# A change to a kernel

A Trainium2 kernel in Tile. Each change is traced through the code before it is run; then its result is given, and at the end why.

## The inputs

From the reference program:

~~~python
D_MODEL = 1024
BATCH = 1
SEQ = 256
DEPTH = 1
CHUNK = 64
HG_HEADS = 8
HG_DK = 64
HG_DV = 64
HG_WIDTH = HG_HEADS * HG_DK
CONV_WIDTH = 512
CONV_K = 3
N_BRANCH = 2
PEER_HEADS = 8
PEER_NKEYS = 128
PEER_N = PEER_NKEYS * PEER_NKEYS
PEER_QDIM = 256
PEER_HALF = PEER_QDIM // 2
PEER_TOPK = 16
PEER_BLOCK = 128
EPS = 1e-6
IN_SPLITS = [HG_WIDTH] * 4 + [CONV_WIDTH] * 3 + [N_BRANCH * D_MODEL]
IN_COLS = sum(IN_SPLITS)
DEPTH_2 = 2
HEAD_DIM = 64
SB_HEADS = 8
SB_WIDTH = SB_HEADS * HEAD_DIM
POOL_WINDOWS = (2, 4, 8, 16)
POOL_WIDTH = D_MODEL // 2
POOL_GROUP = POOL_WIDTH // len(POOL_WINDOWS)
EVEN_IN = 3 * SB_WIDTH + POOL_WIDTH
EVEN_MIX = SB_WIDTH + POOL_WIDTH
MOBA_HEADS = D_MODEL // HEAD_DIM
MOBA_WIDTH = MOBA_HEADS * HEAD_DIM
MOBA_BLOCK = 256
MOBA_TOPK = 3
MOBA_QCHUNK = 16
Q_BLOCK = 128
D_FF = 2816
N_EVEN = (DEPTH_2 + 1) // 2
N_ODD = DEPTH_2 // 2
RMS_EPS = 1e-6
_drawn_inputs = setup_inputs
def setup_inputs(seed=0):
    out = dict(first_inputs(seed))
    for name, value in second_inputs(seed + 1).items():
        if name != "x":
            out[name + "_2"] = value
    return out
def setup_inputs(seed=0):
    import zlib
    import numpy as np
    out = dict(_drawn_inputs(seed))
    spreads = {}
    factors = {'hg_lb_logits': 3.942, 'hg_out_norm_g': 3.575, 'norm_ffn_g': 2.842}
    for name, (base, spread) in spreads.items():
        noise = np.random.default_rng([zlib.crc32(name.encode()), seed]).standard_normal(out[name].shape)
        drawn = base * np.exp(spread * noise) if base else spread * noise
        out[name] = __import__('jax').numpy.asarray(drawn.astype(out[name].dtype))
    for name, factor in factors.items():
        out[name] = (out[name] * factor).astype(out[name].dtype)
    return out
~~~

## The kernel

This version passes the check below. Parts that the changes do not touch are left out, as marked.

~~~python
from contextlib import ExitStack
import numpy as np
import concourse.bacc as bacc
import concourse.bass as bass
import concourse.tile as tile
from concourse import mybir
from concourse.bass_utils import run_bass_kernel_spmd
F32 = mybir.dt.float32
F32R = mybir.dt.float32r
I32 = mybir.dt.int32
U32 = mybir.dt.uint32
U8 = mybir.dt.uint8
AF = mybir.ActivationFunctionType
# ... lines 14 to 20 stand in the diff
KD = D // P
EPS = 1e-6
CB = 8
LEVELS = (4, 8, 16, 32)
BASE = 4
# ... lines 26 to 33 stand in the diff
GAINS = ("norm_mix_g", "norm_ffn_g", "norm_ffn1_2_0", "norm_mix_2_0", "norm_ffn2_2_0",
         "norm_ffn1_2_1", "norm_mix_2_1", "norm_ffn2_2_1", "norm_final_2", "norm_final_g")
VCOLS = {n: i * KD for i, n in enumerate(GAINS)}
_c = len(GAINS) * KD
for _n, _w in (("lb", 8), ("hg_g", 4), ("conv", 12), ("pscale", 4)):
# ... lines 39 to 41 left out
class Net:
    def __init__(self, tc, A, out):
        self.tc, self.nc, self.A, self.out = tc, tc.nc, A, out
        self.order = []
        self.raws, self.his, self.los = {}, {}, {}
        self.c = -1
# ... lines 48 to 56 stand in the diff
            return
        self.raws[i] = self.rawp.tile([P, CB * P], F32, name="raw")
        self.nc.sync.dma_start(self.raws[i], self.A["w"][i])
    def split_hi(self, i):
        if i in self.his or i >= NCHUNK:
            return
        self.load_chunk(i)
        self.his[i] = self.hip.tile([P, CB * P], F32R, name="whi")
        self.nc.scalar.copy(self.his[i], self.raws[i])
    def split_lo(self, i):
# ... lines 67 to 73 stand in the diff
            self.pre(c)
        for i in range(c, c + self.NHI):
            self.split_hi(i)
            self.split_lo(i - 1 if c else i)
        for i in range(c + self.NHI, c + self.NLO + self.NRAW):
# ... lines 79 to 86 stand in the diff
            while s[2] > 0:
                cost = next(s[0], "end")
                if cost == "end":
                    self.sides.remove(s)
                    break
# ... lines 92 to 97 left out
    def hook(self, c, fn):
        self.hooks.append((c, fn))
    def side(self, g, n=1):
        self.sides.append([g, n, 0])
    def drain_sides(self):
        for s in self.sides:
            for _ in s[0]:
                pass
        self.sides = []
# ... lines 107 to 120 left out
        mm(out, wh, xh, start=start, stop=False, skip_group_check=True)
        mm(out, wh, xl, start=False, stop=False, skip_group_check=True)
        mm(out, wl, xh, start=False, stop=stop, skip_group_check=True)
    def pair(self, specs, xh=None, xl=None, nk=KD, pool=None):
        xh = self.xh if xh is None else xh
        xl = self.xl if xl is None else xl
        ps = (pool or self.acc).tile([P, 2, T], F32, name="acc" if pool is None else "sm")
# ... lines 128 to 132 left out
    def tokmajor(self, name, m):
        mm = self.nc.tensor.matmul
        pss = [self.acc.tile([P, 512], F32, name="acc") for _ in range(2)]
        for k in range(KD):
            wh, wl = self.blk(name, k, m, 4)
            for t in range(2):
                xh = self.xh[:, k, t * P:(t + 1) * P]
# ... lines 140 to 144 left out
    def units(self, us):
        for mm, ev in us:
# ... lines 147 to 149 left out
            self.waiting.append(lambda ps=ps, ev=ev: ev(ps))
            if self.norm_pending and self.c - self.first_c < 4:
                continue
            if self.norm_pending:
# ... lines 154 to 156 left out
                def step():
# ... lines 158 to 167 left out
        self.waiting = []
# ... lines 169 to 177 left out
    def stat_k(self, k):
# ... lines 179 to 186 left out
        elif k == 0:
            self.ssum = self.sqp.tile([P, T], F32, name="ssum", bufs=1)
            nc.scalar.activation(self.ssum, xk, AF.Square)
        else:
            sq = self.sqp.tile([P, T], F32, name="sq")
            nc.scalar.activation(sq, xk, AF.Square)
            nc.gpsimd.tensor_tensor(self.ssum, self.ssum, sq, op=ALU.add)
    def rsqrt_a(self, v, w, scale, mul=None):
# ... lines 195 to 197 left out
        nc.vector.tensor_scalar(a, v, scale, EPS if mul is None else 0.0, op0=ALU.mult, op1=ALU.add)
# ... lines 199 to 213 left out
        ps = self.sm.tile([P, 512], F32, name="sm")
# ... lines 215 to 239 left out
    def norm_bcast(self):
        nc = self.nc
        ps = self.sm.tile([P, 2, T], F32, name="sm")
# ... lines 243 to 248 left out
        if self.Rc1 is not None:
            r1 = self.sqp.tile([P, T], F32, name="r1", bufs=1)
            nc.vector.tensor_copy(r1, ps[:, 1, :])
            def rescale():
                for k in range(KD):
                    nc.vector.scalar_tensor_tensor(self.x[:, k, :], self.x[:, k, :], self.gmid[:, k:k + 1],
                                                   r1, op0=ALU.mult, op1=ALU.mult)
# ... lines 256 to 258 left out
        self.nc.vector.tensor_tensor(out, ps, self.R2, op=ALU.mult)
    def split(self, hi, lo, src):
        self.nc.scalar.copy(hi, src)
        self.nc.vector.tensor_tensor(lo, src, hi, op=ALU.subtract)
# ... lines 263 to 283 left out
    def finish_last(self, i, alpha):
        nc = self.nc
        V, S = nc.vector, nc.scalar
# ... lines 287 to 297 left out
        self.last = [self.sqp.tile([P, T], F32, name=n, bufs=1) for n in ("r1", "R")]
# ... lines 299 to 304 left out
    def final(self):
        nc = self.nc
        V, S, G, mm = nc.vector, nc.scalar, nc.gpsimd, nc.tensor.matmul
        ps = self.sm.tile([P, 512], F32, name="sm")
# ... lines 309 to 314 left out
        ps = self.sm.tile([P, 2, T], F32, name="sm")
        self.bcast(ps[:, 0, :], r)
        R = self.sqp.tile([P, T], F32, name="R", bufs=1)
        V.tensor_copy(R, ps[:, 0, :])
        for i in range(4):
            s = slice(2 * i, 2 * i + 2)
            if i < 3:
                V.tensor_tensor(self.x[:, s, :], self.x[:, s, :],
                                R[:, None, :].to_broadcast([P, 2, T]), op=ALU.mult)
            else:
                for k in (6, 7):
                    G.tensor_tensor(self.x[:, k, :], self.x[:, k, :], R, op=ALU.mult)
            o = self.out[2 * i * P:(2 * i + 2) * P, :].rearrange("(k p) t -> p k t", p=P)
            (nc.sync if i < 3 else nc.scalar).dma_start(o, self.x[:, s, :])
    def out_tail(self, name, ks, sl, first, alpha, gcol):
        for i in range(KD // 2):
            for j, k in enumerate(ks):
                for m in (2 * i, 2 * i + 1):
                    self.acc_mm(name, k, m, sl(k), first and j == 0, j == len(ks) - 1)
            self.finish(i, alpha, gcol)
    def run(self, first=0, last=99):
        nc, tc = self.nc, self.tc
        pool = tc.tile_pool
        with pool(name="base", bufs=1) as base, pool(name="sqp", bufs=2) as self.sqp, \
                pool(name="small", bufs=2) as self.small, \
# ... lines 340 to 346 stand in the diff
            self.x = base.tile([P, KD, T], F32, name="x")
            self.xh = base.tile([P, KD, T], F32R, name="xh")
            self.xl = base.tile([P, KD, T], F32R, name="xl")
            self.vec = base.tile([P, NV], F32, name="vec")
# ... lines 351 to 357 stand in the diff
            for i in range(self.NRAW):
                if i > 2:
                    self.load_chunk(i)
                    continue
                self.raws[i] = self.rawp.tile([P, CB * P], F32, name="raw")
                for j in range(2):
                    if i < 2:
                        k = slice(4 * i + 2 * j, 4 * i + 2 * j + 2)
# ... lines 366 to 372 stand in the diff
            nc.vector.memset(self.hsel, 0.0)
            nc.vector.memset(self.hsel[0:64, 0:1], 1.0)
            nc.vector.memset(self.hsel[64:128, 1:2], 1.0)
            for i in range(self.NHI):
                if i > 2:
                    self.split_hi(i)
                    continue
                self.his[i] = self.hip.tile([P, CB * P], F32R, name="whi")
                self.los[i] = self.lop.tile([P, CB * P], F32R, name="wlo")
                for j in range(2):
                    if i < 2:
                        for k in (4 * i + 2 * j, 4 * i + 2 * j + 1):
                            self.norm_k(k, self.gain(GAINS[first]))
                    h = slice(j * hw, j * hw + hw)
                    nc.scalar.copy(self.his[i][:, h], self.raws[i][:, h])
                    nc.vector.tensor_tensor(self.los[i][:, h], self.raws[i][:, h], self.his[i][:, h],
                                            op=ALU.subtract)
            self.norm_pending, self.first_c = True, 1
            for c in range(4):
                for k in (2 * c, 2 * c + 1):
                    self.hook(c, lambda k=k: self.stat_k(k))
            lb = self.lower_bound(base)
            self.hook(4, lambda: next(lb, None))
            self.hook(5, lambda: next(lb, None))
            self.gmid = self.gain("norm_final_g")
            self.gnext = base.tile([P, KD], F32, name="gnext")
            nc.gpsimd.tensor_tensor(self.gnext, self.gmid, self.gain("norm_ffn1_2_0"), op=ALU.mult)
            stages = [
                lambda g: self.mixer1(g), lambda g: self.peer(g),
                lambda g: self.ffn("a0", g), lambda g: self.even(g), lambda g: self.ffn("b0", g),
                lambda g: self.ffn("a1", g), lambda g: self.odd(g), lambda g: self.ffn("b1", g)]
            for i, st in enumerate(stages):
                if i > last:
                    break
                if i < first:
# ... lines 408 to 410 left out
            if last < 90:
                for _ in self.norm_steps():
                    pass
                self.drain_sides()
                for k in range(KD):
                    nc.sync.dma_start(self.out[k * P:(k + 1) * P, :], self.x[:, k, :])
                return
# ... lines 418 to 429 stand in the diff
                self.tc.tile_pool(name="ffa" + tag, bufs=8) as ap:
            ah = {}
            def ev(f, ps):
                gu = wp.tile([P, 2, T], F32, name="gu")
                self.mulR(gu, ps)
# ... lines 435 to 437 left out
                def high():
                    nc.vector.tensor_tensor(s, s, gu[:, 1, :], op=ALU.mult)
                    nc.scalar.copy(hi, s)
                def low():
                    nc.vector.tensor_tensor(lo, s, hi, op=ALU.subtract)
# ... lines 443 to 446 left out
                else:
                    self.hook(self.c + 1, high)
                    self.hook(self.c + 2, low)
            def down(k):
                for m in range(KD):
                    self.acc_mm("down" + tag, k, m, ah[k], k == 0, False)
            tail = 4
            nxt = 0
            for f in range(FF):
# ... lines 456 to 458 left out
                while nxt < min(f - 2, FF - tail - 1) and nxt in ah:
# ... lines 460 to 463 left out
            while nxt < FF - tail:
                down(nxt)
                nxt += 1
            self.out_tail("down" + tag, range(FF - tail, FF), lambda k: ah[k], False, 0.5, gcol)
    def mixer1(self, gcol):
        nc = self.nc
        V, S = nc.vector, nc.scalar
        with self.tc.tile_pool(name="m1", bufs=1) as p1, self.tc.tile_pool(name="m1t", bufs=2) as tp:
            ctx = ExitStack()
            ph = ctx.enter_context(self.tc.tile_pool(name="m1h", bufs=1))
            inner = ExitStack()
            pe = inner.enter_context(self.tc.tile_pool(name="m1e", bufs=2))
            big = lambda n, d=F32, f=4, p=p1: p.tile([P, f, T], d, name=n)
            pr, su, kk, qq = (big(n, p=ph) for n in ("pr", "su", "kk", "qq"))
            v = p1.tile([P, 2, 512], F32, name="v")
            gates = big("gates", F32, 16)
            hg, cbt = big("hg"), big("cb")
            u = p1.tile([P, 4, T + 2], F32, name="u")
# ... lines 482 to 490 stand in the diff
            def ev_f(i, ps):
                s = slice(2 * i, 2 * i + 2)
                self.mulR(pr[:, s, :], ps)
                nc.scalar.activation(pr[:, s, :], pr[:, s, :], AF.Sigmoid)
                yield
                for c in (2 * i, 2 * i + 1):
                    V.tensor_scalar(pr[:, c, :], pr[:, c, :], self.lbt[:, 1, c:c + 1],
                                    self.lbt[:, 0, c:c + 1], op0=ALU.mult, op1=ALU.add)
                yield
                V.tensor_scalar(kk[:, s, :], pr[:, s, :], -1.0, 1.0, op0=ALU.mult, op1=ALU.add)
# ... lines 501 to 506 left out
            def ev_v(ps):
                for t in range(2):
                    nc.scalar.activation(v[:, t, :], ps[t], AF.Copy, scale=self.Rc[:, t:t + 1])
# ... lines 510 to 555 left out
            self.drain_sides()
# ... lines 557 to 576 left out
        nc, V = self.nc, self.nc.vector
# ... lines 578 to 590 left out
    def hgrn(self, ph, qp, E, pr, su, kk, qq, v, masks, oT, hg, late, outs):
        nc = self.nc
        V, S, G, mm = nc.vector, nc.scalar, nc.gpsimd, nc.tensor.matmul
        cols = 4 * T
        flat = lambda t: t.rearrange("p a t -> p (a t)")
# ... lines 596 to 598 left out
        maskf = E[:, 0].rearrange("p a t -> p (a t)")[:, 0:(len(LEVELS) + 1) * P]
# ... lines 600 to 640 left out
        def two_banks(shape):
            return [self.sm.tile(shape, F32, name="sm") for _ in range(2)]
# ... lines 643 to 673 left out
        for li, c in enumerate(levels):
# ... lines 675 to 681 left out
            elif c == 64:
                for t in range(2):
                    ps = two_banks([P, 4, 64])
                    for h in range(8):
                        r = rows_of(qk, h)[:, t * P:(t + 1) * P]
                        mm(ps[h % 2][0:64, h // 2, :], r[:, 0:64], r[:, 64:128], start=True, stop=True,
                           skip_group_check=True)
# ... lines 689 to 692 left out
            else:
                ps = two_banks([P, 4, P])
                for h in range(8):
                    r = rows_of(qk, h)
                    mm(ps[h % 2][:, h // 2, :], r[:, 0:P], r[:, P:T], start=True, stop=True,
                       skip_group_check=True)
# ... lines 699 to 703 left out
            ps = self.sm.tile([P, 512], F32, name="sm")
# ... lines 705 to 713 left out
        ps = self.sm.tile([P, 512], F32, name="sm")
        for t in range(2):
            for i in range(4):
                c = t * 8 + 2 * i
                mm(ps[:, c:c + 2], ssq[:, i, t * P:(t + 1) * P], self.hsel, start=True, stop=True,
                   skip_group_check=True)
# ... lines 720 to 724 left out
        S.copy(rx, r[:, :, None].to_broadcast([P, 16, 64]))
# ... lines 726 to 730 left out
        for h in range(2):
            ps = self.sm.tile([P, 2, T], F32, name="sm")
            for j in range(2):
                for t in range(2):
                    c = t * 8 + 2 * (2 * h + j)
                    mm(ps[:, j, t * P:(t + 1) * P], rx[:, c:c + 2, :].rearrange("p a b -> p (a b)"),
                       self.ident, start=True, stop=True, skip_group_check=True)
            s = slice(2 * h, 2 * h + 2)
            V.tensor_tensor(oT[:, s, :], oT[:, s, :], ps, op=ALU.mult)
            S.copy(yah[:, s, :], oT[:, s, :])
            yield 1.3
            V.tensor_tensor(yal[:, s, :], oT[:, s, :], yah[:, s, :], op=ALU.subtract)
# ... lines 743 to 773 stand in the diff
                def score():
                    p2 = self.sm.tile([P, 2, 2, NKEYS], F32, name="sm")
                    for t in range(2):
# ... lines 777 to 793 stand in the diff
                for k in range(KD):
# ... lines 795 to 826 stand in the diff
                    S.copy(ws[j][0], acts[:, j, :])
            def lo(j):
                if j < NKEYS:
                    V.tensor_tensor(ws[j][1], acts[:, j, :], ws[j][0], op=ALU.subtract)
            def pre(c):
                if c - c0 + 1 not in ws:
# ... lines 833 to 854 stand in the diff
            def tail(i, js):
                for j in js:
                    for m in (2 * i, 2 * i + 1):
                        self.acc_mm("V", j, m, ws[j], j == 0, j == NKEYS - 1)
            n = NKEYS
            for j in range(n - tl):
                for i in range(4):
                    tail(i, [j])
            assert self.ready == n - 1
            self.pre = self.post = None
            self.sqs, gcol = acts[:, 8:24, :].rearrange("p (k c) t -> p k c t", c=2), self.gnext
            tail(0, range(n - 4, n))
            self.finish(0, 1.0, gcol)
            tail(1, range(n - 4, n))
            self.finish(1, 1.0, gcol)
            tail(3, range(n - 4, n - 2))
            tail(2, range(n - 4, n))
# ... lines 872 to 968 stand in the diff
        with self.tc.tile_pool(name="ev", bufs=1) as p1, self.tc.tile_pool(name="evt", bufs=2) as tp:
            big = lambda n, d=F32, f=4: p1.tile([P, f, T], d, name=n)
            v = p1.tile([P, 2, 512], F32, name="v")
            qk = [p1.tile([P, 2, T], F32, name=f"qk{i}") for i in range(4)]
            tri = p1.tile([P, 2, P], F32, name="tri")
            inv = big("inv")
            def consts():
                nc.sync.dma_start(tri, self.A["tri"])
                nc.sync.dma_start(inv, self.A["inv"])
                nc.scalar.preload_act_table_set("natural_log_exp_and_others")
            self.hook(self.c + 4, consts)
            u = p1.tile([P, 4, T + 16], F32, name="u")
            w1, w2 = p1.tile([P, T + 16], F32, name="w1"), p1.tile([P, T + 16], F32, name="w2")
# ... lines 982 to 985 left out
            oh, ol = big("oh", F32R), big("ol", F32R)
# ... lines 987 to 999 left out
            def attn(i):
                zs, ws = [], []
# ... lines 1002 to 1004 left out
                    z = self.sm.tile([P, 512], F32, name="sm")
# ... lines 1006 to 1018 left out
                for j in range(2):
# ... lines 1020 to 1022 left out
                    mm(z[:, T:T + P], tri[:, 0, :], w[:, T:T + P], start=False, stop=True,
                       skip_group_check=True)
# ... lines 1025 to 1028 left out
                o = self.sm.tile([P, 512], F32, name="sm")
# ... lines 1030 to 1040 left out
            def pooling(i):
                for g in (2 * i, 2 * i + 1):
                    src, bufs = u[:, g, :], [w1, w2]
                    for s in range(g + 1):
# ... lines 1045 to 1047 left out
                        src = d
# ... lines 1049 to 1082 left out
            self.drain_sides()
            self.out_tail("ew_out", range(4), sl, False, 1.0, gcol)
    def odd(self, gcol):
        nc = self.nc
        V, S, G, mm = nc.vector, nc.scalar, nc.gpsimd, nc.tensor.matmul
        with self.tc.tile_pool(name="od", bufs=1) as p1, self.tc.tile_pool(name="odt", bufs=2) as tp:
# ... lines 1089 to 1091 left out
            oh, ol = (p1.tile([P, 8, T], F32R, name=n) for n in ("oh", "ol"))
            def consts():
                nc.sync.dma_start(dist, self.A["dist"])
                nc.scalar.preload_act_table_set("natural_log_exp_and_others")
            self.hook(self.c + 4, consts)
            def ev_v(i):
                def f(ps):
                    for t in range(2):
                        S.activation(v[i][:, t, :], ps[t], AF.Copy, scale=self.Rc[:, t:t + 1])
# ... lines 1101 to 1104 left out
            def attn(i):
                ws, sts = [], []
# ... lines 1107 to 1110 left out
                    z = self.sm.tile([P, 512], F32, name="sm")
# ... lines 1112 to 1123 left out
                for w, st in zip(ws, sts):
                    for t, s in sl2:
                        S.activation(w[:, s], w[:, s], AF.Exp, bias=st[:, 2 + t:3 + t], scale=0.125,
                                     accum_out=st[:, 4 + t:5 + t])
# ... lines 1128 to 1135 left out
                    z = self.sm.tile([P, 512], F32, name="sm")
# ... lines 1137 to 1141 left out
                o = self.sm.tile([P, 512], F32, name="sm")
                for j in range(2):
                    h = 2 * i + j
                    w, vv, vs = ws[j], v[h // 8], slice((h % 8) * 64, (h % 8) * 64 + 64)
# ... lines 1146 to 1157 left out
            self.drain_sides()
# ... lines 1159 to 1176 left out
def weights_of(i, order):
    src = sources({n: np.asarray(a) for n, a in i.items()})
    w = np.zeros((NCHUNK, P, CB, P), np.float32)
    for n, (name, k, m) in enumerate(order):
        w[n // CB, :, n % CB, :] = src[name](k, m)
    return w.reshape(NCHUNK, P, CB * P)
def arrays_of(i):
    i = {n: np.asarray(a) for n, a in i.items()}
    A = {"x": np.ascontiguousarray(i["x"][0].T.reshape(KD, P, T).transpose(1, 0, 2))}
    cols = lambda v: np.ascontiguousarray(v.reshape(-1, P).T)
    g = {"norm_mix_g": i["norm_mix_g"][0], "norm_ffn_g": i["norm_ffn_g"][0], "norm_final_g": i["norm_final_g"], "norm_final_2": i["norm_final_2"]}
    for n in ("norm_ffn1_2", "norm_mix_2", "norm_ffn2_2"):
        for l in range(2):
            g[f"{n}_{l}"] = i[n][l]
    vec = np.concatenate([cols(g[n]) for n in GAINS]
                         + [cols(i["hg_lb_logits"][0]), cols(i["hg_lb_logits"][1]), cols(i["hg_out_norm_g"][0])]
                         + [cols(i["conv_w"][0][k]) for k in range(3)]
                         + [cols(i["even_pool_scale_2"][0])], axis=1)
    A["vec"] = np.ascontiguousarray(vec)
    keys = np.stack([i["peer_keys1"][0], i["peer_keys2"][0]], axis=1)
    A["keys"] = np.ascontiguousarray(keys.transpose(3, 0, 1, 2))
    p, c = np.arange(P)[:, None], np.arange(P)[None, :]
# ... lines 1199 to 1206 stand in the diff
    t = np.concatenate([np.broadcast_to(p, (P, P)), np.broadcast_to(p + P, (P, T))], axis=1)
    s = np.concatenate([np.broadcast_to(c, (P, P)), np.broadcast_to(np.arange(T), (P, T))], axis=1)
    A["dist"] = np.where(s <= t, t - s, 1e30).astype(np.float32)
# ... lines 1210 to 1216 stand in the diff
    out = nc.dram_tensor("out_0_dram", (D, T), F32, kind="ExternalOutput").ap()
    E = mybir.EngineType
    with tile.TileContext(nc) as tc, tc.manual_schedule(engines={E.PE, E.DVE, E.Activation, E.SP}):
        net = Net(tc, A, out)
        net.run()
    assert len(net.order) == NBLOCKS
    arrays["w"] = weights_of(inputs, net.order)
    r = run_bass_kernel_spmd(nc, [{"in_" + n: a for n, a in arrays.items()}], core_ids=[0])
    return np.ascontiguousarray(r.results[0]["out_0_dram"].T)[None]
~~~

## The check

Each version is built for the chip and then run in the instruction-level simulator with its race detector on. The run must end, and the outputs must be finite and agree with the reference within bounds. A version can fail by a data race, a semaphore race, a deadlock, NaN or inf, wrong values, a read of memory that it has not written, or a refusal by the build. The simulator fills memory that was never written with NaN and refuses most reads of bytes that still belong to an earlier tile. Tile gives a tile its slot at its first write; tiles of one tag take their slots in the order in which the code first writes them, while other ready work may be reordered; a deadlock over slots is found when the kernel is built. The race detector takes semaphore waits and drains, with what follows from them, as order. Queue order serves between TensorE's matmuls and transposes, except in the row-tile case below; on another engine it does not order a compute instruction's write after an earlier compute instruction's read, whatever the distance. It also counts as data races, when nothing orders them, two engines on one PSUM bank and 32-partition quadrant, reads included; two matmuls from different row tiles of one tiling mode into one bank and quadrant; and two Pool instructions in which different Q7 cores both read or both write the same 16 partitions, the cores being counted from each operand's start partition. A wait on an engine's compute instruction covers its earlier compute instructions. Most reads of SBUF or PSUM bytes last written under another tensor's name are refused, padding included.

## Change 1, to the kernel above

~~~diff
--- before.py
+++ after.py
@@ -14,7 +14,6 @@
 ALU = mybir.AluOpType
 AX = mybir.AxisListType
 PSUM = bass.MemoryType.PSUM
-DRAM = bass.MemoryType.DRAM
 P = 128
 D = 1024
 T = 256
@@ -26,8 +25,8 @@
 NKEYS = 128
 PH = 8
 TOPK = 16
-NZ = 32
-TK = 1.2
+GROUP = 4
+STAGES = 3
 FF = 22
 NBLOCKS = 5220
 NCHUNK = -(-NBLOCKS // CB)
@@ -48,9 +47,9 @@
         self.hooks = []
         self.sides = []
         self.norm_pending, self.norm_wait, self.waiting, self.first_c = False, False, [], None
-        self.nz = 0
         self.sqs = None
         self.pre = self.post = None
+        self.share = False
     NRAW, NHI, NLO = 5, 4, 3
     def load_chunk(self, i):
         if i in self.raws or i >= NCHUNK:
@@ -67,7 +66,8 @@
         if i in self.los or i >= NCHUNK:
             return
         self.los[i] = self.lop.tile([P, CB * P], F32R, name="wlo")
-        self.nc.vector.tensor_tensor(self.los[i], self.raws[i], self.his[i], op=ALU.subtract)
+        e = self.nc.gpsimd if self.share and i % 2 else self.nc.vector
+        e.tensor_tensor(self.los[i], self.raws[i], self.his[i], op=ALU.subtract)
     def boundary(self, c):
         self.c = c
         if self.pre:
@@ -79,8 +79,6 @@
             self.load_chunk(i)
         if self.post:
             self.post(c)
-        if self.nz < NZ and c >= 4:
-            self.zero_fill()
         self.run_hooks(c)
         for s in list(self.sides):
             s[2] += s[1]
@@ -340,7 +338,6 @@
                 pool(name="rawp", bufs=self.NRAW) as self.rawp, \
                 pool(name="hip", bufs=self.NHI) as self.hip, \
                 pool(name="lop", bufs=self.NLO) as self.lop, \
-                pool(name="dram", bufs=1, space=DRAM) as dram, \
                 pool(name="accp", bufs=4, space=PSUM) as self.acc, \
                 pool(name="smp", bufs=4, space=PSUM) as self.sm:
             A = self.A
@@ -351,7 +348,6 @@
             self.ident = base.tile([P, P], F32, name="ident")
             self.ones = base.tile([P, 1], F32, name="ones")
             self.mhalf = base.tile([P, 16], F32, name="mhalf")
-            self.G = dram.tile([NKEYS * NKEYS * T, 1], F32, name="G")
             nc.scalar.dma_start(self.vec, A["vec"])
             nc.scalar.preload_act_table_set("natural_log_exp_and_others")
             hw = CB * P // 2
@@ -366,7 +362,7 @@
                         nc.sync.dma_start(self.x[:, k, :], A["x"][:, k, :])
                     h = slice(j * hw, j * hw + hw)
                     nc.sync.dma_start(self.raws[i][:, h], A["w"][i][:, h])
-            nc.gpsimd.dma_start(self.ident, A["ident"])
+            nc.scalar.dma_start(self.ident, A["ident"])
             nc.vector.memset(self.ones, 1.0)
             nc.vector.memset(self.mhalf, -0.5)
             self.hsel = base.tile([P, 2], F32, name="hsel")
@@ -418,12 +414,6 @@
             self.final()
     def gain(self, name):
         return self.vec[:, VCOLS[name]:VCOLS[name] + KD]
-    def zero_fill(self):
-        n = NKEYS * NKEYS * T // NZ
-        g = self.G.rearrange("(a p r c) o -> a p r (c o)", a=NZ, p=P, c=256)
-        r = n // (P * 256)
-        self.nc.sync.dma_start(g[self.nz], self.zero[:, None, :].to_broadcast([P, r, 256]))
-        self.nz += 1
     def ffn(self, tag, gcol):
         nc = self.nc
         with self.tc.tile_pool(name="ffn" + tag, bufs=3) as wp, \
@@ -482,9 +472,7 @@
             masks = p1.tile([P, len(LEVELS) + 1, P], U8, name="masks")
             E = pe.tile([P, len(LEVELS) + 4, 4, T], F32, name="E", bufs=1)
             maskf = E[:, 0].rearrange("p a t -> p (a t)")[:, 0:(len(LEVELS) + 1) * P]
-            nc.gpsimd.dma_start(maskf.rearrange("p (l s) -> p l s", s=P), self.A["masks"])
-            self.zero = p1.tile([P, 256], F32, name="zero")
-            nc.gpsimd.memset(self.zero, 0.0)
+            nc.sync.dma_start(maskf.rearrange("p (l s) -> p l s", s=P), self.A["masks"])
             nc.gpsimd.memset(u[:, :, 0:2], 0.0)
             def vt(n):
                 return tp.tile([P, 2, T], F32, name=n)
@@ -743,31 +731,34 @@
     def peer(self, gcol):
         nc = self.nc
         V, S, mm = nc.vector, nc.scalar, nc.tensor.matmul
-        with self.tc.tile_pool(name="pe", bufs=1) as p1:
-            acts = p1.tile([P, NKEYS, T], F32, name="acts")
-            tail = acts.rearrange("p j t -> p (j t)")
-            self.top = NKEYS * T
-            def carve(n, dt=F32):
-                self.top -= n
-                a = tail[:, self.top:self.top + n]
-                return a if dt == F32 else a.bitcast(dt)
-            sc = carve(PH * 4 * NKEYS).rearrange("p (h t s n) -> p h t s n", h=PH, t=2, s=2)
-            topk = self.topk(carve, sc)
-            next(topk)
-            live = self.top // T
-            keys = carve(PH * 2 * NKEYS).rearrange("p (h s n) -> p h s n", h=PH, s=2)
+        with self.tc.tile_pool(name="pe", bufs=1) as p1, self.tc.tile_pool(name="peh", bufs=2) as hp:
+            acts = self.acts = p1.tile([P, NKEYS, T], F32, name="acts")
+            self.iota = p1.tile([P, NKEYS], F32, name="iota")
+            self.hot, self.p1 = hp, p1
+            flat = acts.rearrange("p j t -> p (j t)")
+            top = [NKEYS]
+            def rows(n):
+                top[0] -= n
+                return top[0]
+            r = {n: rows(k) for n, k in (("sc", 16), ("val", 2), ("idx", 2), ("idf", 2), ("ab", 2), ("sel", 2),
+                                         ("ts", 1), ("pos", 1), ("gate", 1), ("s2", 1), ("bit", 4), ("cand", 8),
+                                         ("cand2", 1))}
+            live = top[0]
+            kr, qr, xr = rows(8), rows(6), rows(8)
+            keys = flat[:, kr * T:(kr + 8) * T].rearrange("p (h s n) -> p h s n", h=PH, s=2)
             self.hook(self.c + 3, lambda: nc.sync.dma_start(keys, self.A["keys"]))
-            qv = [carve(2 * T).rearrange("p (s t) -> p s t", s=2) for _ in range(3)]
-            xn = carve(KD * T).rearrange("p (k t) -> p k t", k=KD)
+            self.hook(self.c + 4, lambda: nc.sync.dma_start(self.iota, self.A["iota"]))
+            qv = [acts[:, qr + 2 * i:qr + 2 * i + 2, :] for i in range(3)]
+            xn = acts[:, xr:xr + 8, :]
             def normed():
                 for k in range(KD):
                     g = VCOLS["norm_ffn_g"] + k
                     V.scalar_tensor_tensor(xn[:, k, :], self.x[:, k, :], self.vec[:, g:g + 1], self.R,
                                            op0=ALU.mult, op1=ALU.mult)
-                    yield 0.33
-            assert self.nz == NZ
-            while self.nz < NZ:
-                self.zero_fill()
+                    yield 0.5
+            self.share = True
+            self.scored = 0
+            self.passed, self.done = 0, 0
             def ev(h, ps):
                 q = qv[h % 3]
                 self.mulR(q, ps)
@@ -777,17 +768,28 @@
                         for s in range(2):
                             mm(p2[:, t, s, :], q[:, s, t * P:(t + 1) * P], keys[:, h, s, :], start=True,
                                stop=True, skip_group_check=True)
-                    S.copy(sc[:, h], p2)
+                    d = acts[:, r["sc"] + 2 * h:r["sc"] + 2 * h + 2, :]
+                    S.copy(d.rearrange("p s (t n) -> p t s n", t=2), p2)
+                    self.scored = h + 1
                 self.hook(self.c + 2, score)
                 if h == 0:
-                    self.side(normed(), 0.6)
-                    self.hook(self.c + 2, lambda: self.side(topk, TK))
+                    self.side(normed(), 0.8)
+                    self.hook(self.c + 2, lambda: self.side(self.select(r), 2.0))
             us = self.pairs([(("wq", 2 * h), ("wq", 2 * h + 1)) for h in range(PH)], ev)
             self.units(us[:-1])
             ps = us[-1][0]()
             for k in range(KD):
                 self.split(self.xh[:, k, :], self.xl[:, k, :], xn[:, k, :])
             us[-1][1](ps)
+            def gelu(j, ps):
+                d, n = acts[:, j - 1:j + 1, :], GROUP * self.passed
+                if n < T:
+                    S.activation(d[:, :, n:], ps[:, :, n:], AF.Gelu)
+                if n:
+                    t = hp.tile([P, 2, T], F32, name="ge", bufs=1)
+                    S.activation(t[:, :, :n], ps[:, :, :n], AF.Gelu)
+                    V.tensor_tensor(d[:, :, :n], d[:, :, :n], t[:, :, :n], op=ALU.mult)
+                self.done = j + 1
             for j in range(NKEYS):
                 if j % 2 == 0:
                     ps = self.acc.tile([P, 2, T], F32, name="acc")
@@ -795,32 +797,13 @@
                     self.mm3(ps[:, j % 2, :], "U", k, j, self.xh[:, k, :], self.xl[:, k, :],
                              k == 0 and j % 2 == 0, k == KD - 1)
                 if j == live:
-                    self.drain_sides()
-                if j % 2 == 1:
-                    def gelu(j=j, ps=ps):
-                        S.activation(acts[:, j - 1:j + 1, :], ps, AF.Gelu)
-                    if j < NKEYS - 1:
-                        gelu()
-            gv = self.G.rearrange("(j p t) o -> p j (t o)", p=P, t=T)
-            gt, ws, tl = {}, {}, 4
-            def gload(q):
-                if q >= NKEYS // 4:
-                    return
-                src = gv[:, 4 * q:4 * q + 4, :]
-                if q == 0:
-                    bufs = [self.sqp.tile([P, T], F32, name=n, bufs=b)
-                            for n, b in (("sq", 2), ("sq", 2), ("ssum", 1), ("r1", 1))]
-                    for i in range(4):
-                        nc.gpsimd.dma_start(bufs[i], src[:, i, :])
-                        gt[i] = bufs[i]
-                    return
-                buf = self.xh[:, 4:8, :].bitcast(F32) if q == 1 else acts[:, 4 * q - 8:4 * q - 4, :]
-                nc.gpsimd.dma_start(buf, src)
-                for i in range(4):
-                    gt[4 * q + i] = buf[:, i, :]
-            def weigh(j):
-                if j < NKEYS:
-                    V.tensor_tensor(acts[:, j, :], acts[:, j, :], gt[j], op=ALU.mult)
+                    assert self.passed, "the rows of the selection are still in use"
+                if j % 2 == 1 and j < NKEYS - 1:
+                    gelu(j, ps)
+            self.drain_sides()
+            assert self.passed == T // GROUP
+            self.share = False
+            ws, tl = {}, 4
             def hi(j):
                 if j < NKEYS:
                     ws[j] = (self.xh[:, j % 8, :], self.xl[:, j % 8, :])
@@ -833,22 +816,15 @@
                     hi(c - c0 + 1)
             def post(c):
                 j = c - c0
-                if j % 4 == 3:
-                    gload(j // 4 + 2)
                 while self.ready < min(j + 1 + max(0, j - 119), NKEYS - 1):
                     self.ready += 1
                     if self.ready not in ws:
                         hi(self.ready)
                     lo(self.ready)
-                    weigh(self.ready + 1)
             self.ready = 0
-            gload(0)
-            weigh(0)
-            weigh(1)
             hi(0)
             lo(0)
-            gelu()
-            gload(1)
+            gelu(NKEYS - 1, ps)
             c0 = len(self.order) // CB
             self.pre, self.post = pre, post
             self.open_acc()
@@ -872,97 +848,142 @@
             self.finish(2, 1.0, gcol)
             tail(3, range(n - 2, n))
             self.finish(3, 1.0, gcol)
-    def topk(self, carve, sc):
-        nc, tc = self.nc, self.tc
+    def select(self, r):
+        nc = self.nc
         V, S = nc.vector, nc.scalar
-        iot = carve(16)
-        tok = carve(2)
-        def consts():
-            nc.sync.dma_start(iot, self.A["iota"])
-            nc.sync.dma_start(tok, self.A["tok"])
-        self.hook(self.c + 4, consts)
-        adr = carve(PH * 2 * TOPK, I32).rearrange("p (h t k) -> p h t k", h=PH, t=2)
-        gat = carve(PH * 2 * TOPK).rearrange("p (h t k) -> p h t k", h=PH, t=2)
-        NB = 2
-        val = [carve(64).rearrange("p (t s k) -> p t s k", t=2, s=2) for _ in range(NB)]
-        idx = [carve(64, U32).rearrange("p (t s k) -> p t s k", t=2, s=2) for _ in range(NB)]
-        idf = [carve(64).rearrange("p (t s k) -> p t s k", t=2, s=2) for _ in range(NB)]
-        s2 = carve(4 * NKEYS).rearrange("p (t s n) -> p t s n", t=2, s=2)
-        cand = [carve(512).rearrange("p (t n) -> p t n", t=2) for _ in range(NB)]
-        cand2 = carve(512).rearrange("p (t n) -> p t n", t=2)
-        ts = [carve(32).rearrange("p (t k) -> p t k", t=2) for _ in range(NB)]
-        pos = [carve(32, U32).rearrange("p (t k) -> p t k", t=2) for _ in range(NB)]
-        ab = carve(64, U32).rearrange("p (t s k) -> p t s k", t=2, s=2)
-        abf = carve(64).rearrange("p (t s k) -> p t s k", t=2, s=2)
-        oh = carve(1024).rearrange("p (x k n) -> p x k n", x=4, k=TOPK)
-        sel = carve(64).rearrange("p (t s k) -> p t s k", t=2, s=2)
-        sm_ = carve(8)
-        af = carve(32).rearrange("p (t k) -> p t k", t=2)
-        yield 0
-        for h in range(PH):
-            b = h % NB
-            for t in range(2):
+        acts, iota = self.acts, self.iota
+        H16 = PH * TOPK
+        for t in range(2):
+            half = slice(t * P, t * P + P)
+            def row(n, i=0, dt=F32):
+                a = acts[:, r[n] + i, half]
+                return a if dt == F32 else a.bitcast(dt)
+            def heads(a):
+                return a.rearrange("p (h k) -> p h k", h=PH)
+            s2, c2 = row("s2"), row("cand2")
+            val, idx = [row("val", s) for s in range(2)], [row("idx", s, U32) for s in range(2)]
+            ts, pos = row("ts"), row("pos", 0, U32)
+            for h in range(PH):
+                while h >= self.scored:
+                    yield 100.0
                 for s in range(2):
-                    src, tmp = sc[:, h, t, s, :], s2[:, t, s, :]
-                    vv, ii = val[b][:, t, s, :], idx[b][:, t, s, :]
+                    src = row("sc", 2 * h + s)
+                    vv, ii = val[s][:, h * 16:h * 16 + 16], idx[s][:, h * 16:h * 16 + 16]
                     V.max(vv[:, 0:8], src)
                     V.max_index(ii[:, 0:8], vv[:, 0:8], src)
-                    yield 0.42
-                    V.match_replace(out=tmp, in_to_replace=vv[:, 0:8], in_values=src, imm_value=-3e38)
-                    V.max(vv[:, 8:16], tmp)
-                    V.max_index(ii[:, 8:16], vv[:, 8:16], tmp)
-                    yield 0.63
-            V.tensor_copy(idf[b], idx[b])
-            for t in range(2):
-                c3 = cand[b][:, t, :].rearrange("p (a c) -> p a c", a=TOPK)
-                V.tensor_tensor(c3, val[b][:, t, 0, :, None].to_broadcast([P, TOPK, TOPK]),
-                                val[b][:, t, 1, None, :].to_broadcast([P, TOPK, TOPK]), op=ALU.add)
-                vv, ii = ts[b][:, t, :], pos[b][:, t, :]
-                V.max(vv[:, 0:8], cand[b][:, t, :])
-                yield 1.0
-                V.max_index(ii[:, 0:8], vv[:, 0:8], cand[b][:, t, :])
-                V.match_replace(out=cand2[:, t, :], in_to_replace=vv[:, 0:8], in_values=cand[b][:, t, :],
-                                imm_value=-3e38)
-                yield 0.67
-                V.max(vv[:, 8:16], cand2[:, t, :])
-                V.max_index(ii[:, 8:16], vv[:, 8:16], cand2[:, t, :])
-                yield 0.7
-            V.tensor_scalar(ab[:, :, 0, :], pos[b], 4, None, op0=ALU.logical_shift_right)
-            V.tensor_scalar(ab[:, :, 1, :], pos[b], 15, None, op0=ALU.bitwise_and)
-            V.tensor_copy(abf, ab)
-            ohx = oh
-            V.tensor_tensor(ohx, abf.rearrange("p t s k -> p (t s) k")[:, :, :, None]
-                            .to_broadcast([P, 4, TOPK, TOPK]),
-                            iot[:, None, None, :].to_broadcast([P, 4, TOPK, TOPK]), op=ALU.is_equal)
-            yield 1.5
-            V.tensor_tensor(ohx, ohx, idf[b].rearrange("p t s k -> p (t s) k")[:, :, None, :]
-                            .to_broadcast([P, 4, TOPK, TOPK]), op=ALU.mult)
-            yield 1.13
-            V.reduce_sum(sel.rearrange("p t s k -> p (t s) k"), ohx, axis=AX.X)
-            yield 1.13
-            V.tensor_scalar(af, sel[:, :, 0, :], float(NKEYS), None, op0=ALU.mult)
-            V.tensor_tensor(af, af, sel[:, :, 1, :], op=ALU.add)
-            for t in range(2):
-                V.tensor_scalar(adr[:, h, t, :], af[:, t, :], float(T), tok[:, t:t + 1], op0=ALU.mult,
-                                op1=ALU.add)
-                V.tensor_scalar(sm_[:, t:t + 1], ts[b][:, t, 0:1], -1.0, None, op0=ALU.mult)
-                S.activation(gat[:, h, t, :], ts[b][:, t, :], AF.Exp, bias=sm_[:, t:t + 1],
-                             accum_out=sm_[:, 2 + t:3 + t])
+                    yield 0.68
+                    V.match_replace(out=s2, in_to_replace=vv[:, 0:8], in_values=src, imm_value=-3e38)
+                    V.max(vv[:, 8:16], s2)
+                    V.max_index(ii[:, 8:16], vv[:, 8:16], s2)
+                    yield 1.02
+            a4, b4 = heads(val[0]), heads(val[1])
+            cr = acts[:, r["cand"]:r["cand"] + PH, half]
+            for k in range(5):
+                na, nb = (1 << k, 16 >> k) if k < 4 else (1, 1)
+                a0 = (1 << k) - 1
+                V.tensor_tensor(cr[:, :, 16 * k:16 * k + na * nb].rearrange("p h (a b) -> p h a b", a=na),
+                                a4[:, :, a0:a0 + na, None].to_broadcast([P, PH, na, nb]),
+                                b4[:, :, None, 0:nb].to_broadcast([P, PH, na, nb]), op=ALU.add)
+                if k % 2:
+                    yield 0.6
+            for h in range(PH):
+                c = cr[:, h, 0:65]
+                vv, ii = ts[:, h * 16:h * 16 + 16], pos[:, h * 16:h * 16 + 16]
+                V.max(vv[:, 0:8], c)
+                V.max_index(ii[:, 0:8], vv[:, 0:8], c)
+                V.match_replace(out=c2[:, 0:65], in_to_replace=vv[:, 0:8], in_values=c, imm_value=-3e38)
+                yield 0.83
+                V.max(vv[:, 8:16], c2[:, 0:65])
+                V.max_index(ii[:, 8:16], vv[:, 8:16], c2[:, 0:65])
+                yield 0.53
+            bk, bq, br, bs = (row("bit", i, U32) for i in range(4))
+            f = [row("bit", i) for i in range(4)]
+            ab = [row("ab", s) for s in range(2)]
+            V.tensor_scalar(bk, pos, 4, None, op0=ALU.logical_shift_right)
+            V.tensor_scalar(bq, pos, 15, None, op0=ALU.bitwise_and)
+            V.tensor_scalar(br, bk, -1.0, 4.0, op0=ALU.mult, op1=ALU.add)
+            V.tensor_tensor(bs, bq, br, op=ALU.logical_shift_right)
+            yield 0.9
+            V.tensor_copy(ab[0], bs)
+            V.tensor_tensor(bs, bs, br, op=ALU.logical_shift_left)
+            V.tensor_tensor(ab[1], bq, bs, op=ALU.subtract)
+            yield 0.8
+            V.memset(bs, 1)
+            V.tensor_tensor(br, bs, bk, op=ALU.logical_shift_left)
+            V.tensor_copy(f[1], br)
+            V.scalar_tensor_tensor(ab[0], f[1], -1.0, ab[0], op0=ALU.add, op1=ALU.add)
+            yield 0.9
+            idf = [row("idf", s) for s in range(2)]
+            for s in range(2):
+                V.tensor_copy(idf[s], idx[s])
+            gate, g3 = row("gate"), heads(row("gate"))
+            V.tensor_tensor(g3, heads(ts), heads(ts)[:, :, 0:1].to_broadcast([P, PH, TOPK]), op=ALU.subtract)
+            S.activation(gate, gate, AF.Exp)
+            yield 0.8
+            sel = [row("sel", s) for s in range(2)]
+            oh = acts[:, r["sc"]:r["sc"] + 16, half].rearrange("p r (k a) -> p r k a", a=TOPK)
+            for s in range(2):
+                V.tensor_tensor(oh, ab[s].rearrange("p (r k) -> p r k", k=8)[:, :, :, None]
+                                .to_broadcast([P, 16, 8, TOPK]),
+                                iota[:, None, None, 0:TOPK].to_broadcast([P, 16, 8, TOPK]), op=ALU.is_equal)
+                yield 2.3
+                for i in range(2):
+                    o = oh[:, i::2]
+                    V.tensor_tensor(o, o, heads(idf[s])[:, :, None, :].to_broadcast([P, PH, 8, TOPK]),
+                                    op=ALU.mult)
+                    yield 1.2
+                V.reduce_sum(sel[s].rearrange("p (r k) -> p r k", k=8), oh, axis=AX.X)
+                yield 2.3
+            z = row("s2")
+            V.reduce_sum(z[:, 0:PH], g3, axis=AX.X)
+            V.reciprocal(z[:, PH:2 * PH], z[:, 0:PH])
+            V.tensor_tensor(g3, g3, z[:, PH:2 * PH, None].to_broadcast([P, PH, TOPK]), op=ALU.mult)
+            ps = self.sm.tile([P, 4, P], F32, name="sm")
+            for i, a in enumerate((gate, sel[0], sel[1])):
+                nc.tensor.transpose(ps[:, i, :], a, self.ident)
+            tr = self.hot.tile([P, 3, P], F32, name="tr")
+            S.copy(tr, ps[:, 0:3, :])
+            yield 0.7
+            self.side(self.gating(t, tr), 0.5 if t == 0 else 0.75)
+            for x in self.sides:
+                if x[0].__name__ == "select":
+                    x[1] = 1.0
+    def gating(self, t, tr):
+        nc = self.nc
+        V, S = nc.vector, nc.scalar
+        acts, G = self.acts, GROUP
+        n = P // G
+        first, second, prod = {}, {}, {}
+        def hots(g):
+            a, b = (self.hot.tile([P, G, NKEYS], F32, name=x) for x in ("ha", "hb"))
+            for o, i in ((b, 1), (a, 2)):
+                V.tensor_tensor(o, tr[:, i, g * G:g * G + G, None].to_broadcast([P, G, NKEYS]),
+                                self.iota[:, None, :].to_broadcast([P, G, NKEYS]), op=ALU.is_equal)
+            first[g], second[g] = b, a
+        def scale(g):
+            for q in range(G):
+                i = g * G + q
+                S.activation(first[g][:, q, :], first[g][:, q, :], AF.Copy, scale=tr[:, 0, i:i + 1])
+        def product(g):
+            prod[g] = ps = self.sm.tile([P, G, NKEYS], F32, name="sm")
+            a, b = second.pop(g), first.pop(g)
+            for q in range(G):
+                nc.tensor.matmul(ps[:, q, :], a[:, q, :], b[:, q, :], start=True, stop=True,
+                                 skip_group_check=True)
+        def use(g):
+            ps, J = prod.pop(g), self.done
+            s = slice(t * P + g * G, t * P + g * G + G)
+            o = ps.rearrange("p q j -> p j q")
+            if J:
+                V.tensor_tensor(acts[:, 0:J, s], acts[:, 0:J, s], o[:, 0:J, :], op=ALU.mult)
+            if J < NKEYS:
+                S.copy(acts[:, J:, s], o[:, J:, :])
+            self.passed += 1
+        for step in range(n + STAGES):
+            for d, f in ((3, use), (2, product), (1, scale), (0, hots)):
+                if 0 <= step - d < n:
+                    f(step - d)
             yield 1.0
-            V.reciprocal(sm_[:, 4:6], sm_[:, 2:4])
-            for t in range(2):
-                V.tensor_scalar(gat[:, h, t, :], gat[:, h, t, :], sm_[:, 4 + t:5 + t], None, op0=ALU.mult)
-            cur = []
-            for t in range(2):
-                for k in range(TOPK):
-                    d = nc.gpsimd.indirect_dma_start(
-                        out=self.G, out_offset=bass.IndirectOffsetOnAxis(ap=adr[:, h, t, k:k + 1], axis=0),
-                        in_=gat[:, h, t, k:k + 1], in_offset=None, compute_op=ALU.add)
-                    for e in cur:
-                        tc.declare_no_dep(d.ins, e.ins, reason="distinct experts of one head, or tokens")
-                    cur.append(d)
-                    if k % 8 == 7:
-                        yield 0.15
     def even(self, gcol):
         nc = self.nc
         V, S, G, mm = nc.vector, nc.scalar, nc.gpsimd, nc.tensor.matmul
@@ -1199,8 +1220,7 @@
     A["ident"] = np.eye(P, dtype=np.float32)
     A["masks"] = np.stack([((p // (2 * l) == c // (2 * l)) & (p % (2 * l) < l) & (c % (2 * l) >= l))
                            for l in LEVELS] + [(p // BASE == c // BASE) & (p <= c)], axis=1).astype(np.float32)
-    A["iota"] = np.broadcast_to(np.arange(16, dtype=np.float32), (P, 16)).copy()
-    A["tok"] = (np.arange(P)[:, None] + np.array([[0, P]])).astype(np.float32)
+    A["iota"] = np.broadcast_to(np.arange(NKEYS, dtype=np.float32), (P, NKEYS)).copy()
     A["tri"] = np.ascontiguousarray(np.stack([-(p >= c).astype(np.float32), -np.ones((P, P), np.float32)], axis=1))
     cnt = np.stack([1.0 / np.minimum(np.arange(T) + 1, w) for w in (2, 4, 8, 16)]).astype(np.float32)
     A["inv"] = np.ascontiguousarray(np.broadcast_to(cnt, (P, 4, T)))
@@ -1210,7 +1230,7 @@
     return A
 def kernel(**inputs):
     arrays = arrays_of(inputs)
-    nc = bacc.Bacc("TRN2", target_bir_lowering=False, num_devices=1)
+    nc = bacc.Bacc("TRN2", target_bir_lowering=False, num_devices=1, dynamic_dma_scratch_size=1024)
     A = {n: nc.dram_tensor("in_" + n, a.shape, mybir.dt.from_np(a.dtype), kind="ExternalInput").ap()
          for n, a in arrays.items()}
     A["w"] = nc.dram_tensor("in_w", (NCHUNK, P, CB * P), F32, kind="ExternalInput").ap()
~~~

### Trace

1. Hunks in order.
 - Constants: DRAM, NZ and TK go; `GROUP = 4` and `STAGES = 3` arrive.
 - `split_lo`: odd chunks go to Pool while `self.share` is set.
 - `zero_fill`, the DRAM tile `G` and the `zero` tile go; the `ident` and `masks` loads move to the scalar and sync queues.
 - `peer`: the selection's buffers become rows of `acts` [P,128,256]; new tiles are `iota` and pool `peh` (bufs=2: `ha`, `hb`, `tr`; `ge` bufs=1).
 - `gelu`: splits at column `n = GROUP * self.passed`.
 - The tail loses `gload` and `weigh`.
 - `topk` is replaced by `select` and `gating`, which use `sm` banks.
 - Host: `iota` grows to 128 columns and `tok` goes. `dynamic_dma_scratch_size=1024`.

2. Row map. The counts sum to 16+2+2+2+2+2+1+1+1+1+4+8+1 = 43, so `live` = 85. sc is rows 112–127, bit 94–97, cand 86–93 and cand2 85. Then keys are 77–84, qv 71–76 and xn 63–70. Each token half uses 128 of the row's 256 columns, so nothing overlaps.

3. Candidate list: is the reduced set complete? Block k adds a0 = 2^k−1 with na = 2^k and nb = 16>>k: a=0 with 16 b, a=1,2 with 8, a=3..6 with 4, a=7..14 with 2, and a=15 with 1. A pair in the top 16 needs (a+1)(b+1) ≤ 16, and every such pair is present. That makes 65 entries, columns 0..64 of each half row. Columns 65..127 of the cand and cand2 halves are never written by `select`. Its own reads use `0:65`.

4. Decode. pos = 16k+q; bk = k, bq = q, br = 4−k, bs = q>>(4−k). `ab[1]` is q−(bs<<br). `f[1]` reuses bq's row after bq's last read, and `ab[0]` = 2^k−1+bs. For k=4, q=0 this gives a=15, b=0. The formulas agree with step 3.

5. One-hot and product. `oh` overwrites this half's sc columns after all heads of that half have been read. `tr` has slots on partitions and tokens in columns. The matmul gives [second key, first key]; U block j is the first key and its partition the second, so the orientation fits. Four fp32 blocks of 128 fill one 2 KiB bank in disjoint columns, each single-shot, so bits cleared by a later start lose no partial sum.

6. Score waiting. `yield 100.0` would cost many boundaries at rate 2.0 if the omitted accounting simply subtracts it. One head costs 2×(0.68+1.02) = 3.4, about 1.7 boundaries; a head arrives every 16 blocks, two boundaries. The early heads are held back together by the norm, which gives slack. Probably the branch is not taken; the decrement line is left out.

7. Timeline of the sides, with one boundary per chunk, which is one U row j. Costs of one `select` half:
 - heads 16×1.7 = 27.2, candidate adds 1.2, second top-16 8×1.36 = 10.9;
 - decode, idf and exp 0.9+0.8+0.9+0.8 = 3.4, one-hots 2×7.0 = 14, end 0.7.
 The sum is about 57.4. The first half at rate 2.0 takes about 29 boundaries from roughly peer chunk 7, so it ends near j = 20, the wq units having taken 16 chunks.

8. Then `self.side(self.gating(t, tr), 0.5 if t == 0 else 0.75)` starts gating(0), and `x[1] = 1.0` slows the selection. gating has n+STAGES = 35 steps of cost 1.0, so at 0.5 it steps at relative boundaries 1,3,5,...,69. `use(g)` is at step g+3, boundary 7+2g: use(0) at 7, use(27) at 61, use(31) at 69. The second selection half, at rate 1.0, ends near boundary 57, about j = 77, before row 85 is overwritten. gating(1) starts there; at 0.75 its first use is five boundaries later, about 62.

9. Question: do the two gatings share state that needs one to finish first? `self.passed += 1` is common to both, and `gelu` takes `n = GROUP * self.passed` as "columns 0..n−1 hold the gate". At boundary 62, gating(0) has used 28 groups (columns 0..111) and gating(1) one (columns 128..131). passed = 29, so n = 116. Columns 112..115 have no gate yet, and columns 128..131 do but count as not passed. No printed line makes gating(1) wait for gating(0).

10. Consequence in `gelu`. `S.activation(d[:, :, n:], ...)` overwrites gates already placed in columns 128..131, and `V.tensor_tensor(d[:, :, :n], d[:, :, :n], t...)` reads rows j−1 and j at columns not yet gated. Near j = 83 those are keys rows, written and finite: wrong values. At j = 85, relative boundary about 65, gating(0) has reached group 29 and gating(1) groups 0 and 1 or 2, so n is about 128 or more. Row 85 at columns 120..127 is then read. That is the cand2 row past column 64, which by step 3 nobody wrote; `use(30)` and `use(31)` would write it only later. Rows 86 and 87 at j = 87 are the same with cand. `assert self.passed` tests only for non-zero.

11. Is the overlap sensitive to the estimate? 57.4 boundaries against 69 is fixed by printed yields and rates; a later start shifts both. The window is about seven boundaries long and lies over j about 82–89, so row 85 falls inside it unless the offset is several chunks away.

12. Slots of `ha` and `hb`, bufs=2. After a step, two tiles of one gating are live, so with both gatings alive the demand is four. hots(0) of gating(1) on VectorE needs a slot whose reader is a product one or two boundaries later on TensorE. TensorE can get there on the lo chunks already split (two ahead), and `sm` reaches four live banks at worst. By hand this squeezes through, so a slot deadlock at the build is possible but not shown.

13. Remaining places. Odd `split_lo` on Pool reads SBUF only, legal. Moving plain loads to sync and scalar keeps them legal. New space is about 13.5 KiB against about 15 KiB freed if the scratch argument counts per partition; the total cannot be formed. `drain_sides` after U completes the count to 64, so the final assert holds.

14. Weighing. The interleaved gatings break the meaning of `passed` on every schedule, since this is program order. The first refused event is probably the multiply reading acts row 85 before any write, where bytes of an earlier pool may lie; wrong finite values come next, a slot deadlock after that. The forecast is an unwritten read.

Verdict before the run: it reads memory that it has not written, or goes out of bounds (chance of passing: 22 in 100).

### Result

The version deadlocked.

~~~text
DeadlockException: Deadlock detected!
Tile hb_6497 (needed by I-6498, InstTensorTensor from kernel.py::960) is waiting for a slot of tag 'hb' (without tag= or offset=, a tile's tag is its name) of pool 'peh' (bufs=2); all of that tag's slots are held by hb_6402, hb_6447.
Tile raw_6593 (needed by I-6594, InstDMACopy from kernel.py::58) is waiting for a slot of tag 'raw' (without tag= or offset=, a tile's tag is its name) of pool 'rawp' (bufs=5); all of that tag's slots are held by raw_6340, raw_6388, raw_6433, raw_6483, raw_6543.
If the tiles on a line above must be live at the same time, raise bufs= for their tag or give some of them another tag.
  line 1239, in kernel: with tile.TileContext(nc) as tc, tc.manual_schedule(engines={E.PE, E.DVE, E.Activation, E.SP}):
~~~

## Trying a fix

Step 12 found the shared slots and step 9 the missing wait: `hb_6402` and `hb_6447` fill both `hb` slots while `hb_6497` waits, and `raw_6593` is stuck behind it. A repair can make gating(1) wait for gating(0), which also restores the meaning of `passed`; more `bufs` would not.

~~~diff
--- before.py
+++ after.py
@@ -955,4 +955,6 @@
         n = P // G
         first, second, prod = {}, {}, {}
+        while self.passed < t * n:
+            yield 1.0
         def hots(g):
             a, b = (self.hot.tile([P, G, NKEYS], F32, name=x) for x in ("ha", "hb"))
~~~

One gating alone emits `product(g - 2)` before `hots(g)`, so two slots suffice, and `passed` again counts leading columns. The drain reaches gating(0) before gating(1), so the wait ends. More of gating(1) now falls into the drain, which program order allows. Remaining risks are hidden faults: the selection finishing after row 85 is overwritten, a race on the rows of `acts`, or unprinted accounting for `yield 100.0`. Chance of passing: 75 in 100.

The patched version passed the check.

The run bears out that keeping the second gating behind the first removes the slot deadlock, and the outputs then agree; on a chip the patched version was not run. The wait cures the fault and gives up only the overlap of the two gatings, likely leaving more of the second to `drain_sides`. `assert self.passed` still tests only for non-zero and could demand that the selection has ended. That larger `bufs` would leave `passed` wrong was not run.

## Why change 1 failed

With DVE and PE in `manual_schedule`, a new tile is sure only of a slot whose last reader comes earlier in program order. A later reader can still free the slot, but only if it can be reached without work that stands behind the waiting write. One gating keeps this with two slots, since each step runs `product` before `hots`; two generators that take turns do not. Before the change, `topk` was one generator on buffers carved once from `acts`, with no rotating tags to share.

On a chip. The build stops while the instructions are being ordered, so no program exists and nothing reaches a chip.

The trace in hindsight. Step 12 went wrong. It found the demand of four against bufs=2, then closed with "By hand this squeezes through" on the assumption that TensorE would run far enough ahead of VectorE. No sequence of steps was worked through to test it. Laying `for d, f in ((3, use), (2, product), (1, scale), (0, hots))` out at rates 0.5 and 0.75 shows the slower gating opening a new `hb` two boundaries after its last one, with the faster gating opening one between; the slower one's old tile is then released only by its following step. This layout takes the accounting in lines 92 to 97, which are left out, to subtract each cost, and the message does not say which gating owns which `hb` tile. VectorE, listed in `manual_schedule`, also carries later work behind the waiting write.

Step 14 ranked the slot deadlock last, although a build failure precedes any simulated read. Steps 8 and 9 did find the overlap, the true root. The wrong `n` of steps 9 and 10 is a sound second fault by the code, not run by itself; the patched version lacks it, because the columns are filled in order and `GROUP * self.passed` again counts a prefix.

To carry over. When two generators that allocate from the same tags can be alive together, write out their steps at their rates and check that each new tile's slot is freed by a step that comes earlier, or by a later one that needs nothing queued behind the waiting write; settle this build-time question before ranking run-time faults.
